# A change to a kernel

A Trainium2 kernel in Tile for eight cores. Each change is traced through the code before it is run; then its result is given, and at the end why.

## The inputs

From the reference program:

~~~python
D_MODEL = 2048
BATCH = 1
SEQ = 512
DEPTH = 1
N_MIXERS = 2
GRID_W = 64
N_HEADS = 16
HEAD_DIM = D_MODEL // N_HEADS
WIN_H_MAX = 8
WIN_W = 16
CONV_WIDTH = 31
D_FF = 4 * D_MODEL
N_CONV_LAYERS = (DEPTH + N_MIXERS - 1) // N_MIXERS
N_NA_LAYERS = DEPTH // N_MIXERS
NORM_EPS = 1e-5
kernel_name = "hybrid_conformer_natten_encoder"
_drawn_inputs = setup_float32
def setup_float32(seed: int = 0) -> dict:
    key = jax.random.key(0)
    ks = jax.random.split(key, 24)
    def nrm(k, shape, scale):
        return jax.random.normal(k, shape, jnp.float32) * scale
    d = D_MODEL
    return {
        "x": nrm(ks[0], (BATCH, SEQ, d), 1.0),
        "norm_mix_g": 1.0 + nrm(ks[1], (DEPTH, d), 0.02),
        "norm_ffn_g": 1.0 + nrm(ks[2], (DEPTH, d), 0.02),
        "final_norm_g": 1.0 + nrm(ks[3], (d,), 0.02),
        "conv_w_pw1": nrm(ks[4], (N_CONV_LAYERS, d, 2 * d), d ** -0.5),
        "conv_b_pw1": nrm(ks[5], (N_CONV_LAYERS, 2 * d), 0.02),
        "conv_w_dw": nrm(ks[6], (N_CONV_LAYERS, CONV_WIDTH, d), CONV_WIDTH ** -0.5),
        "conv_b_dw": nrm(ks[7], (N_CONV_LAYERS, d), 0.02),
        "conv_ln_g": 1.0 + nrm(ks[8], (N_CONV_LAYERS, d), 0.02),
        "conv_ln_b": nrm(ks[9], (N_CONV_LAYERS, d), 0.02),
        "conv_w_pw2": nrm(ks[10], (N_CONV_LAYERS, d, d), d ** -0.5),
        "conv_b_pw2": nrm(ks[11], (N_CONV_LAYERS, d), 0.02),
        "na_w_qkv": nrm(ks[12], (N_NA_LAYERS, d, 3 * d), d ** -0.5),
        "na_b_qkv": nrm(ks[13], (N_NA_LAYERS, 3 * d), 0.02),
        "na_rpb": nrm(ks[14], (N_NA_LAYERS, N_HEADS, 2 * WIN_H_MAX - 1, 2 * WIN_W - 1), 0.1),
        "na_w_o": nrm(ks[15], (N_NA_LAYERS, d, d), d ** -0.5),
        "na_b_o": nrm(ks[16], (N_NA_LAYERS, d), 0.02),
        "ffn_w_up": nrm(ks[17], (DEPTH, d, D_FF), d ** -0.5),
        "ffn_w_down": nrm(ks[18], (DEPTH, D_FF, d), D_FF ** -0.5),
    }
def setup_float32(seed=0):
    import zlib
    import numpy as np
    out = dict(_drawn_inputs(seed))
    spreads = {}
    factors = {'norm_mix_g': 4.394,
     'norm_ffn_g': 3.32,
     'final_norm_g': 8.683,
     'conv_b_pw1': 4.394,
     'conv_ln_g': 4.199,
     'conv_ln_b': 4.88,
     'conv_b_pw2': 3.203,
     'conv_b_dw': 7.13}
    for name, (base, spread) in spreads.items():
        noise = np.random.default_rng([zlib.crc32(name.encode()), seed]).standard_normal(out[name].shape)
        drawn = base * np.exp(spread * noise) if base else spread * noise
        out[name] = __import__('jax').numpy.asarray(drawn.astype(out[name].dtype))
    for name, factor in factors.items():
        out[name] = (out[name] * factor).astype(out[name].dtype)
    return out
def setup_inputs():
    return {k: jnp.asarray(v).astype(jnp.bfloat16) for k, v in setup_float32(0).items()}
~~~

## The kernel

This version passes the check below.

~~~python
from contextlib import ExitStack
import concourse.bass as bass
from concourse import masks, mybir
BF = mybir.dt.bfloat16
F32 = mybir.dt.float32
I32 = mybir.dt.int32
ALU = mybir.AluOpType
ACT = mybir.ActivationFunctionType
ENG = mybir.EngineType
AX = mybir.AxisListType
R8 = ("core_a", "core_b", "hbm")
G8 = [list(range(8))]
T, D, FF = 512, 2048, 8192
EPS = 1e-5
MAGIC = float(0x5F3759DF)
AO, AN = (0, 224), (224, 288)
LO, NT = (0, 208), (208, 304)
SBLK = ((0, 80), (0, 128, 176))
def input_shard_spec():
    return {
        "x": (None, None, R8),
        "norm_mix_g": (None, R8),
        "conv_w_dw": (None, None, R8),
        "conv_b_dw": (None, R8),
        "conv_ln_g": (None, R8),
        "conv_ln_b": (None, R8),
        "conv_w_pw2": (None, None, R8),
        "conv_b_pw2": (None, R8),
        "norm_ffn_g": (None, R8),
        "final_norm_g": (R8,),
        "ffn_w_up": (None, None, R8),
        "ffn_w_down": (None, None, R8),
    }
def kernel(tc, ins, outs):
    nc = tc.nc
    V, S, P, TE, SP = nc.vector, nc.scalar, nc.gpsimd, nc.tensor, nc.sync
    out = outs[0][0]
    x = ins["x"][0]
    sync_dep = mybir.DependencyInfo(mybir.DependencyClass.Sync, mybir.DependencyReason.DATA)
    def gate(dma, inst):
        tc.add_manual_dep(dma.ins, inst.ins.name, sync_dep, reason="paces a weights load")
    def rsqrt(pool, v, n, tag, scale=1.0, bias=0.0):
        hx = pool.tile([128, n], F32, name=f"hx_{tag}")
        y = pool.tile([128, n], F32, name=f"y_{tag}")
        t = pool.tile([128, n], F32, name=f"t_{tag}")
        if scale == 1.0 and bias == 0.0:
            z = v
        else:
            zt = pool.tile([128, n], F32, name=f"z_{tag}")
            z = zt[:]
            V.tensor_scalar(out=z, in0=v, scalar1=scale, scalar2=bias, op0=ALU.mult, op1=ALU.add)
        V.tensor_scalar(out=y[:].bitcast(I32), in0=z.bitcast(I32), scalar1=-0.5, scalar2=MAGIC, op0=ALU.mult, op1=ALU.add)
        V.tensor_scalar(out=hx[:], in0=v, scalar1=0.5 * scale, scalar2=0.5 * bias, op0=ALU.mult, op1=ALU.add)
        for _ in range(2):
            if n == 1:
                V.tensor_scalar(out=t[:], in0=y[:], scalar1=y[:, 0:1], scalar2=hx[:, 0:1], op0=ALU.mult, op1=ALU.mult)
            else:
                V.tensor_tensor(out=t[:], in0=y[:], in1=y[:], op=ALU.mult)
                V.tensor_tensor(out=t[:], in0=t[:], in1=hx[:], op=ALU.mult)
            V.scalar_tensor_tensor(out=y[:], in0=t[:], scalar=1.5, in1=y[:], op0=ALU.subtract, op1=ALU.mult)
        return y
    es = ExitStack()
    with es:
        per = es.enter_context(tc.sbuf_pool(name="per", bufs=1))
        wk = es.enter_context(tc.sbuf_pool(name="wk", bufs=2))
        psm = es.enter_context(tc.psum_pool(name="psm", bufs=4))
        pst = es.enter_context(tc.psum_pool(name="pst", bufs=2))
        psc = es.enter_context(tc.psum_pool(name="psc", bufs=2))
        up = [per.tile([128, 16, 256], BF, name=f"up{j}") for j in range(4)]
        dn = [per.tile([128, 8, 2, 256], BF, name=f"dn{j}") for j in range(4)]
        h_all = [[per.tile([128, 8, NT[h]], BF, name=f"ha{h}{c}") for c in range(2)] for h in range(2)]
        ss_all = per.tile([128, 8, 4], F32, name="ssa")
        hnat = per.tile([128, 4, 256], BF, name="hnat")
        r2sq = per.tile([128, 4], F32, name="r2sq")
        gfin = per.tile([128, 256], BF, name="gfin")
        ident = per.tile([128, 128], BF, name="ident")
        s_all = [None, [per.tile([128, 8, NT[1]], BF, name=f"sa1{c}") for c in range(2)]]
        st_all = [per.tile([128, 8, 2, 2 * len(SBLK[h])], F32, name=f"sta{h}") for h in range(2)]
        pw2 = per.tile([128, 16, 256], BF, name="pw2")
        xTr = per.tile([128, 2, 512], BF, name="xTr")
        xTbg = per.tile([128, 2, 512], BF, name="xTbg")
        hb = per.tile([128, 2, 512], BF, name="hb")
        identf = per.tile([128, 128], F32, name="identf")
        ones1 = per.tile([128, 1], BF, name="ones1")
        prm = per.tile([128, 12], F32, name="prm")
        bg5 = per.tile([128, 2], F32, name="bg5")
        bpg = per.tile([128, 2], F32, name="bpg")
        y = [per.tile([128, 2, NT[h]], BF, name=f"y{h}") for h in range(2)]
        sq = [per.tile([128, 2, NT[h]], BF, name=f"sq{h}") for h in range(2)]
        early = tc.sbuf_pool(name="early", bufs=1)
        ep = early.__enter__()
        s_all[0] = [ep.tile([128, 8, NT[0]], BF, name=f"sa0{c}") for c in range(2)]
        xs = [ep.tile([128, 2, 256], BF, name=f"xs{h}") for h in range(2)]
        xT = [[ep.tile([128, 8, AN[h]], BF, name=f"xT{h}{c}") for c in range(2)] for h in range(2)]
        xg = [ep.tile([128, 512], BF, name=f"xg{c}") for c in range(2)]
        ssx_all = ep.tile([128, 8, 4], F32, name="ssxa")
        rB = ep.tile([128, 512], F32, name="rB")
        w1 = [ep.tile([128, 8, 2, 256], BF, name=f"w1_{c}") for c in range(2)]
        MD = [ep.tile([128, 2, 36, 32], BF, name=f"MD{c}") for c in range(4)]
        U = ep.tile([128, 2, 4, 136], BF, name="U")
        onesr = ep.tile([128, 96], BF, name="onesr")
        wz = hb[:].rearrange("p m t -> p (m t)")[:, 0:512]
        grow = ep.tile([2, 128], BF, name="grow")
        prows = ep.tile([12, 128], BF, name="prows")
        wrow = ep.tile([62, 4, 32], BF, name="wrow")
        bd_row = ep.tile([1, 8, 32], BF, name="bd_row")
        bd2 = ep.tile([128, 8, 4, 32], BF, name="bd2")
        gm = ep.tile([128, 2], F32, name="gm")
        man = tc.manual_schedule(engines={ENG.PE, ENG.DVE, ENG.Activation, ENG.SP, ENG.Pool})
        man.__enter__()
        S.dma_start(out=grow[:], in_=ins["norm_mix_g"][0].rearrange("(c f) -> c f", f=128))
        for h in range(2):
            SP.dma_start(out=xs[h][:], in_=x[256 * h:256 * h + 256, :].rearrange("(b p) d -> p b d", p=128))
        pid = SP.partition_id()
        c0 = pid * 256
        masks.make_identity(nc, ident[:])
        wdv = ins["conv_w_dw"][0].rearrange("t (c j f) -> (t c) j f", c=2, j=4)
        def load_param(e, i):
            nm = ("conv_ln_g", "conv_ln_b", "conv_b_pw2", "norm_ffn_g")[i]
            e.dma_start(out=prows[4 + 2 * i:6 + 2 * i, :], in_=ins[nm][0].rearrange("(c f) -> c f", f=128))
        V.memset(wz, 0.0)
        warm = wk.tile([128, 1], F32, name="warm")
        V.memset(warm[:], 0.0)
        S.activation(warm[:], warm[:], ACT.Silu)
        load_param(S, 3)
        load_param(S, 2)
        S.dma_start(out=bd_row[:], in_=ins["conv_b_dw"].rearrange("o (c f) -> o c f", f=32))
        V.memset(U[:], 0.0)
        Tt = ep.tile([128, 2, 4, 36], BF, name="Tt")
        V.memset(Tt[:], 0.0)
        V.memset(ones1[:], 1.0)
        P.memset(bd2[:], 0.0)
        V.memset(onesr[:], 1.0)
        i32 = ep.tile([128, 32], BF, name="i32")
        for q in range(4):
            V.tensor_copy(i32[32 * q:32 * q + 32, :], ident[32 * q:32 * q + 32, 32 * q:32 * q + 32])
        V.tensor_copy(identf[:], ident[:])
        w1v = ins["conv_w_pw1"][0].rearrange("(r c p) (g n) -> p c r g n", c=2, p=128, g=2)
        def load_w1(c, rr, g, after=None):
            d = SP.dma_start(out=w1[c][:, 4 * rr:4 * rr + 4, g, :], in_=w1v[:, c, 4 * rr:4 * rr + 4, g, bass.ds(c0, 256)])
            if after is not None:
                gate(d, after)
        load_w1(0, 0, 1)
        b1 = ins["conv_b_pw1"][0].rearrange("(g n) -> g n", g=2)
        for g in range(2):
            SP.dma_start(out=prows[2 * g:2 * g + 2, :], in_=b1[g, bass.ds(c0, 256)].rearrange("(c f) -> c f", f=128))
        pw2v = ins["conv_w_pw2"][0].rearrange("(k p) n -> p k n", p=128)
        upv = ins["ffn_w_up"][0].rearrange("(k p) n -> p k n", p=128)
        dnv = ins["ffn_w_down"][0].rearrange("(r m p) n -> p r m n", p=128, m=8)
        pieces = []
        for q in range(4):
            ks = slice(4 * q, 4 * q + 4)
            pieces.append((pw2[:, ks, :], pw2v[:, ks, :]))
        for j in range(4):
            for q in range(4):
                ks = slice(4 * q, 4 * q + 4)
                pieces.append((up[j][:, ks, :], upv[:, ks, 256 * j:256 * j + 256]))
        for j in range(4):
            for m in range(2):
                for q in range(2):
                    rs = slice(4 * q, 4 * q + 4)
                    pieces.append((dn[j][:, rs, m, :], dnv[:, rs, 2 * j + m, :]))
        pieces.append((gfin[:], ins["final_norm_g"][:].unsqueeze(0).to_broadcast([128, 256])))
        def feed(after, n=1):
            for _ in range(min(n, len(pieces))):
                o, i = pieces.pop(0)
                gate(SP.dma_start(out=o, in_=i), after)
        pace = {"on": False, "cols": 0}
        def tick(inst, n):
            if pace["on"]:
                pace["cols"] += n
                if pace["cols"] >= 1500:
                    pace["cols"] = 0
                    feed(inst)
        b_a, b_g, ln_g, ln_b, b_p2, g_f = (prm[:, 2 * a:2 * a + 2] for a in range(6))
        def warm_pe(n):
            for _ in range(n):
                wp = psc.tile([128, 512], F32, name="bc")
                TE.matmul(wp[:], wz[:, 0:128], wz, start=True, stop=True)
        def mix_gain():
            pp = pst.tile([128, 2], BF, name="tr")
            TE.transpose(pp[:], grow[:], ident[0:2, 0:2])
            V.tensor_copy(gm[:], pp[:])
        def params():
            pp = pst.tile([128, 12], BF, name="tr")
            TE.transpose(pp[:], prows[:], ident[0:12, 0:12])
            S.copy(prm[:], pp[:])
            S.activation(bg5[:], pp[:, 2:4], ACT.Copy, scale=0.5)
        def taps():
            pw = psc.tile([32, 4, 62], F32, name="bc")
            for j in range(4):
                TE.matmul(pw[:, j, :], wrow[:, j, :], ident[0:62, 0:62], start=True, stop=True)
            for q in range(4):
                o = Tt[32 * q:32 * q + 32, :, :, 4 - q:35 - q].rearrange("p c j t -> p j t c")
                i = pw[:].rearrange("p j (t c) -> p j t c", c=2)
                V.tensor_scalar(out=o, in0=i, scalar1=0.5, scalar2=None, op0=ALU.mult)
            S.copy(bd2[0:1, :, :, :], bd_row[:].unsqueeze(2).to_broadcast([1, 8, 4, 32]))
        def tap_matrix(cj, e):
            c, j = cj // 2, 2 * (cj % 2)
            e.tensor_tensor(
                out=MD[cj][:], in0=i32[:].unsqueeze(1).unsqueeze(1).to_broadcast([128, 2, 36, 32]),
                in1=Tt[:, c, j:j + 2, :].unsqueeze(3).to_broadcast([128, 2, 36, 32]), op=ALU.mult)
        def x_half(h):
            tp = pst.tile([128, 2, 256], BF, name="tr")
            for c in range(2):
                for b in range(2):
                    TE.transpose(tp[:, c, 128 * b:128 * b + 128], xs[h][:, b, 128 * c:128 * c + 128], ident[:])
            return tp
        def x_half_out(h, tp):
            for c in range(2):
                l = V.tensor_scalar(out=xg[c][:, 256 * h:256 * h + 256], in0=tp[:, c, :], scalar1=gm[:, c:c + 1], scalar2=None, op0=ALU.mult)
                first = l if c == 0 else first
            S.copy(xTr[:, :, 256 * h:256 * h + 256], tp[:])
            return first
        def send(cc, sem, dst, src):
            inc = cc.remote_dma_broadcast_einops(dst, src, remote_sem=sem, repeat="R p f -> S p R f")
            cc.wait_inc(sem, inc, acquire=[dst])
        def x_stats(h):
            for b in range(2):
                scr = wk.tile([128, 256], BF, name="scr2", bufs=1)
                S.activation(scr[:], xs[h][:, b, :], ACT.Square, accum_out=ssx[:, 2 * h + b:2 * h + b + 1])
        def x_scale():
            v = wk.tile([128, 4], F32, name="xv")
            V.tensor_reduce(out=v[:], in_=ssx_all[:].rearrange("p r s -> p s r"), axis=AX.X, op=ALU.add)
            return rsqrt(wk, v[:], 4, "x", 1.0 / D, EPS)
        def x_scale_rows(r):
            bt = psc.tile([128, 512], F32, name="bc")
            for b in range(4):
                TE.transpose(bt[:, 128 * b:128 * b + 128], r[:, b:b + 1].to_broadcast([128, 128]), identf[:])
            S.copy(rB[:], bt[:])
        def proj_mm(a, h, g, co, c, first, last, rr=None):
            ps = a[2 * co + 1 - g]
            for r in (range(8) if rr is None else range(4 * rr, 4 * rr + 4)):
                l = TE.matmul(ps[:], w1[c][:, r, g, co * 128:co * 128 + 128], xT[h][c][:, r, :],
                              start=(first and r == 0), stop=(last and r == 7))
                tick(l, AN[h])
        def glu_gate(gp, h, co):
            tg = wk.tile([128, AN[h]], F32, name="tg")
            V.tensor_tensor(out=tg[:], in0=gp[:], in1=rB[:, AO[h]:AO[h] + AN[h]], op=ALU.mult)
            S.activation(tg[:], tg[:], ACT.Tanh, bias=bg5[:, co:co + 1], scale=0.5)
            return tg
        def glu_out(ap, h, co, th):
            ar = wk.tile([128, AN[h]], F32, name="ar")
            V.tensor_tensor(out=ar[:], in0=ap[:], in1=rB[:, AO[h]:AO[h] + AN[h]], op=ALU.mult)
            V.tensor_scalar(out=ar[:], in0=ar[:], scalar1=b_a[:, co:co + 1], scalar2=None, op0=ALU.add)
            n = AN[h] // 4
            un = wk.tile([128, 4, n], BF, name="un")
            V.scalar_tensor_tensor(out=un[:].rearrange("p q i -> p i q"), in0=th[:].rearrange("p (i q) -> p i q", q=4), scalar=1.0,
                                   in1=ar[:].rearrange("p (i q) -> p i q", q=4), op0=ALU.add, op1=ALU.mult)
            i0 = 4 + AO[h] // 4
            for j in range(4):
                for q in range(4):
                    o = U[32 * q:32 * q + 32, co, j, i0:i0 + n]
                    i = un[32 * j:32 * j + 32, q, :]
                    if q < 2:
                        V.tensor_copy(o, i)
                    else:
                        S.copy(o, i)
        def conv_mm(h, c):
            n = NT[h] // 4
            cv = [psm.tile([128, 2, n], F32, name="mm") for _ in range(2)]
            for j in range(4):
                TE.matmul(cv[j % 2][:, j // 2, :], bd2[:, 4 * c + j, :, :], onesr[:, 0:n], start=True, stop=False)
                for d in range(9):
                    o = LO[h] // 4 + d
                    last = TE.matmul(cv[j % 2][:, j // 2, :], MD[2 * c + j // 2][:, j % 2, 4 * d:4 * d + 4, :], U[:, c, j, o:o + n],
                                     start=False, stop=(d == 8))
                    tick(last, n)
            return cv
        def conv_out(h, c, cv):
            n = NT[h] // 4
            for j in range(4):
                js = slice(32 * j, 32 * j + 32)
                for p in range(4):
                    o = y[h][js, c, p * n:p * n + n]
                    i = cv[j % 2][96 - 32 * p:128 - 32 * p, j // 2, :]
                    if j % 2 == 0:
                        V.tensor_copy(o, i)
                    else:
                        S.copy(o, i)
                if j % 2:
                    js = slice(32 * j - 32, 32 * j + 32)
                    V.tensor_tensor(out=sq[h][js, c, :], in0=y[h][js, c, :], in1=y[h][js, c, :], op=ALU.mult)
        def stats(h, cc, sem):
            nb = len(SBLK[h])
            sp_ = pst.tile([128, 2, 2 * nb], F32, name="tr")
            for c in range(2):
                for i, src in enumerate((y[h], sq[h])):
                    for b, t0 in enumerate(SBLK[h]):
                        TE.matmul(sp_[:, c, nb * i + b:nb * i + b + 1], src[:, c, t0:t0 + 128], ones1[:], start=True, stop=True)
            ss = wk.tile([128, 2, 2 * nb], F32, name=f"stl{h}")
            V.tensor_scalar(out=ss[:], in0=sp_[:], scalar1=1.0 / D, scalar2=None, op0=ALU.mult)
            inc = cc.remote_dma_broadcast_einops(st_all[h][:], ss[:], remote_sem=sem, repeat="R p c f -> S p R c f")
            cc.wait_inc(sem, inc, acquire=[st_all[h][:]])
        def ln_stats(h):
            nb = len(SBLK[h])
            e = wk.tile([128, 2 * nb], F32, name=f"lnE{h}")
            first = V.tensor_reduce(out=e[:], in_=st_all[h][:].rearrange("p r c s -> p s (r c)"), axis=AX.X, op=ALU.add)
            v = wk.tile([128, nb], F32, name=f"lnV{h}")
            V.tensor_tensor(out=v[:], in0=e[:, 0:nb], in1=e[:, 0:nb], op=ALU.mult)
            V.tensor_tensor(out=v[:], in0=e[:, nb:2 * nb], in1=v[:], op=ALU.subtract)
            V.tensor_scalar(out=v[:], in0=v[:], scalar1=0.0, scalar2=EPS, op0=ALU.max, op1=ALU.add)
            r = rsqrt(wk, v[:], nb, f"ln{h}")
            mr = wk.tile([128, nb], F32, name=f"lnM{h}")
            V.tensor_tensor(out=mr[:], in0=e[:, 0:nb], in1=r[:], op=ALU.mult)
            return r, mr
        def ln_apply(h, r, mr, cc, sems):
            bc = []
            for src in (r, mr):
                bt = psc.tile([128, NT[1]], F32, name="bc")
                for b, t0 in enumerate(SBLK[h]):
                    TE.transpose(bt[:, t0:t0 + 128], src[:, b:b + 1].to_broadcast([128, 128]), identf[:])
                bc.append(bt)
            for c in range(2):
                t1 = wk.tile([128, NT[h]], F32, name="t1")
                V.tensor_tensor(out=t1[:], in0=y[h][:, c, :], in1=bc[0][:, 0:NT[h]], op=ALU.mult)
                V.tensor_tensor(out=t1[:], in0=t1[:], in1=bc[1][:, 0:NT[h]], op=ALU.subtract)
                sl = wk.tile([128, NT[h]], BF, name="sl")
                S.activation(sl[:], t1[:], ACT.Silu, bias=ln_b[:, c:c + 1], scale=ln_g[:, c:c + 1])
                send(cc, sems[c], s_all[h][c][:], sl[:])
        def pw2_stage(h, cc, sems):
            lo, hi = LO[h], LO[h] + NT[h]
            def tok(ap):
                return ap.rearrange("d (i p) -> d p i", p=4)
            def pos(ap):
                return ap.rearrange("d (p i) -> d p i", p=4)
            ps = [psm.tile([128, NT[h]], F32, name="mm") for _ in range(2)]
            for m in range(2):
                for c in range(2):
                    for r in range(8):
                        l = TE.matmul(ps[m][:], pw2[:, 2 * r + c, 128 * m:128 * m + 128], s_all[h][c][:, r, :],
                                      start=(c == 0 and r == 0), stop=(c == 1 and r == 7))
                        tick(l, NT[h])
                hg = wk.tile([128, NT[h]], BF, name="hg")
                V.scalar_tensor_tensor(out=tok(hg[:]), in0=pos(ps[m][:]), scalar=g_f[:, m:m + 1], in1=tok(xTbg[:, m, lo:hi]),
                                       op0=ALU.mult, op1=ALU.add)
                send(cc, sems[m], h_all[h][m][:], hg[:])
            for m in range(2):
                V.scalar_tensor_tensor(out=tok(hb[:, m, lo:hi]), in0=pos(ps[m][:]), scalar=b_p2[:, m:m + 1], in1=tok(xTr[:, m, lo:hi]),
                                       op0=ALU.add, op1=ALU.add)
        def h_natural(b, ssl):
            tp = pst.tile([128, 256], BF, name="tr")
            for m in range(2):
                TE.transpose(tp[:, 128 * m:128 * m + 128], hb[:, m, 128 * b:128 * b + 128], ident[:])
            V.tensor_copy(hnat[:, b, :], tp[:])
            scr = wk.tile([128, 256], BF, name="scr2", bufs=1)
            S.activation(scr[:], tp[:], ACT.Square, accum_out=ssl[:, b:b + 1])
        def x_residual():
            V.tensor_tensor(out=bpg[:], in0=b_p2, in1=g_f, op=ALU.mult)
            for m in range(2):
                S.activation(xTbg[:, m, :], xTr[:, m, :], ACT.Identity, bias=bpg[:, m:m + 1], scale=g_f[:, m:m + 1])
        def up_mm(h, m, c, ps):
            for r in range(8):
                l = TE.matmul(ps[:], up[m // 2][:, 2 * r + c, 128 * (m % 2):128 * (m % 2) + 128], h_all[h][c][:, r, :],
                              start=(c == 0 and r == 0), stop=(c == 1 and r == 7))
            return l
        def up_out(h, ps):
            rl = wk.tile([128, NT[h]], BF, name="rl")
            S.activation(rl[:], ps[:], ACT.Relu)
            fs = wk.tile([128, NT[h]], BF, name="fs", bufs=4)
            V.tensor_tensor(out=fs[:], in0=rl[:], in1=rl[:], op=ALU.mult)
            return fs
        def up_tile(h):
            return psm.tile([128, NT[h]], F32, name="mm")
        ssx = wk.tile([128, 4], F32, name="ssx")
        with tc.collective(replica_groups=G8, sems=11, stream="a",
                           shared_outs=[t[:] for hh in xT for t in hh] + [t[:] for t in s_all[0] + h_all[0]]
                           + [t[:] for t in st_all] + [ssx_all[:]]) as cc:
            sm = cc.sems
            P.dma_start(out=wrow[:], in_=wdv)
            for i in range(2):
                load_param(P, i)
            warm_pe(5)
            mix_gain()
            x_stats(0)
            l = x_half_out(0, x_half(0))
            for rr, g in ((0, 0), (1, 1), (1, 0)):
                load_w1(0, rr, g, l)
            for rr in range(2):
                for g in (1, 0):
                    load_w1(1, rr, g)
            send(cc, sm[0], xT[0][0][:], xg[0][:, AO[0]:AO[0] + AN[0]])
            x_stats(1)
            send(cc, sm[2], ssx_all[:], ssx[:])
            send(cc, sm[1], xT[0][1][:], xg[1][:, AO[0]:AO[0] + AN[0]])
            tp1 = x_half(1)
            warm_pe(3)
            taps()
            warm_pe(4)
            tap_matrix(2, P)
            tap_matrix(0, V)
            x_half_out(1, tp1)
            send(cc, sm[3], xT[1][0][:], xg[0][:, AO[1]:AO[1] + AN[1]])
            send(cc, sm[4], xT[1][1][:], xg[1][:, AO[1]:AO[1] + AN[1]])
            tap_matrix(3, P)
            a = [psm.tile([128, AN[0]], F32, name="mm") for _ in range(4)]
            for rr in range(2):
                for g in (1, 0):
                    for co in range(2):
                        proj_mm(a, 0, g, co, 0, True, False, rr)
            r = x_scale()
            tap_matrix(1, V)
            x_scale_rows(r)
            params()
            pace["on"] = True
            for co in range(2):
                for rr in range(2):
                    for g in (1, 0):
                        proj_mm(a, 0, g, co, 1, False, True, rr)
            def proj(co, g):
                ps = psm.tile([128, AN[1]], F32, name="mm")
                proj_mm({2 * co + 1 - g: ps}, 1, g, co, 0, True, False)
                proj_mm({2 * co + 1 - g: ps}, 1, g, co, 1, False, True)
                return ps
            glu_out(a[1], 0, 0, glu_gate(a[0], 0, 0))
            cv0 = conv_mm(0, 0)
            glu_out(a[3], 0, 1, glu_gate(a[2], 0, 1))
            conv_out(0, 0, cv0)
            ga = proj(0, 1)
            cv1 = conv_mm(0, 1)
            conv_out(0, 1, cv1)
            th = glu_gate(ga, 1, 0)
            aa = psm.tile([128, AN[1]], F32, name="mm")
            proj_mm({1: aa}, 1, 0, 0, 0, True, False)
            stats(0, cc, sm[5])
            x_residual()
            proj_mm({1: aa}, 1, 0, 0, 1, False, True)
            glu_out(aa, 1, 0, th)
            r, mr = ln_stats(0)
            ga = proj(1, 1)
            ln_apply(0, r, mr, cc, sm[6:8])
            th = glu_gate(ga, 1, 1)
            pace["on"] = False
            aa = proj(1, 0)
            glu_out(aa, 1, 1, th)
            cv0 = conv_mm(1, 0)
            conv_out(1, 0, cv0)
            pace["on"] = True
            pw2_stage(0, cc, sm[8:10])
            pace["on"] = False
            cv1 = conv_mm(1, 1)
            conv_out(1, 1, cv1)
            ups = [up_tile(0), up_tile(0)]
            up_mm(0, 0, 0, ups[0])
            stats(1, cc, sm[10])
        early.__exit__(None, None, None)
        fpool = es.enter_context(tc.sbuf_pool(name="fpool", bufs=1))
        f = [fpool.tile([128, 8, 512], BF, name=f"f{m}") for m in range(8)]
        fin = [up[b][:].rearrange("p k n -> p (k n)")[:, 0:2064].bitcast(F32).rearrange("p (r f) -> p r f", r=8) for b in range(4)]
        with tc.collective(replica_groups=G8, sems=21, stream="b",
                           shared_outs=[t[:] for t in f] + [ss_all[:]]
                           + [t[:] for t in s_all[1] + h_all[1]]) as cc:
            sm = cc.sems
            def send_f(h, m, fs):
                send(cc, sm[h * 8 + m], f[m][:, :, LO[h]:LO[h] + NT[h]], fs[:])
            up_mm(0, 1, 0, ups[1])
            for m in range(8):
                if m < 2:
                    u = ups[m]
                else:
                    u = up_tile(0)
                    up_mm(0, m, 0, u)
                if m == 3:
                    ln_apply(1, r, mr, cc, sm[17:19])
                l = up_mm(0, m, 1, u)
                send_f(0, m, up_out(0, u))
                if m in (0, 1, 6, 7):
                    feed(l, 1)
                if m == 0:
                    r, mr = ln_stats(1)
                if m == 5:
                    pw2_stage(1, cc, sm[19:21])
            ssl = wk.tile([128, 4], F32, name="ssl")
            ups = [up_tile(1), up_tile(1)]
            for m in range(2):
                up_mm(1, m, 0, ups[m])
            for m in range(8):
                if m < 2:
                    u = ups[m]
                else:
                    u = up_tile(1)
                    up_mm(1, m, 0, u)
                l = up_mm(1, m, 1, u)
                send_f(1, m, up_out(1, u))
                feed(l, 1 if m < 6 else len(pieces))
                if m < 4:
                    h_natural(m, ssl)
                if m == 3:
                    send(cc, sm[16], ss_all[:], ssl[:])
            V.tensor_reduce(out=r2sq[:], in_=ss_all[:].rearrange("p r s -> p s r"), axis=AX.X, op=ALU.add)
            V.tensor_scalar(out=r2sq[:], in0=r2sq[:], scalar1=1.0 / D, scalar2=EPS, op0=ALU.mult, op1=ALU.add)
            V.reciprocal(r2sq[:], r2sq[:])
        epst = wk.tile([128, 1], F32, name="epst")
        V.memset(epst[:], EPS)
        root = wk.tile([128, 1], F32, name="root")
        S.activation(root[:], epst[:], ACT.Sqrt)
        fin3 = [up[3][:].rearrange("p k n -> p (k n)")[:, 2048 * i:2048 * i + 1024].bitcast(F32).rearrange("p (r f) -> p r f", r=8)
                for i in range(2)]
        sf3 = per.tile([128, 8, 2], F32, name="sf3")
        with tc.collective(replica_groups=G8, sems=6, stream="a", shared_outs=fin[0:3] + fin3 + [sf3[:]]) as cc:
            sm = cc.sems
            def inv_rms(ss):
                sf = wk.tile([128, 1], F32, name="sf")
                V.tensor_reduce(out=sf[:], in_=ss, axis=AX.X, op=ALU.add)
                rt = wk.tile([128, 1], F32, name="rt")
                S.activation(rt[:], sf[:], ACT.Sqrt, bias=epst[:, 0:1], scale=1.0 / D)
                rf = wk.tile([128, 1], F32, name="rf")
                V.reciprocal(rf[:], rt[:])
                return rf
            def down(ps, b, lo, hi):
                for m in range(8):
                    for r in range(8):
                        TE.matmul(ps[:], f[m][:, r, 128 * b:128 * b + 128], dn[m // 2][:, r, m % 2, lo:hi],
                                  start=(m == 0 and r == 0), stop=(m == 7 and r == 7))
            for b in range(3):
                ps = psm.tile([128, 256], F32, name="mm")
                down(ps, b, 0, 256)
                h2 = wk.tile([128, 256], F32, name="h2")
                V.scalar_tensor_tensor(out=h2[:], in0=ps[:], scalar=r2sq[:, b:b + 1], in1=hnat[:, b, :],
                                       op0=ALU.mult, op1=ALU.add)
                msg = wk.tile([128, 129], F32, name="msg")
                scr = wk.tile([128, 256], BF, name="scr2", bufs=1)
                S.activation(scr[:], h2[:], ACT.Square, accum_out=msg[:, 128:129])
                V.tensor_tensor(out=msg[:, 0:128].bitcast(BF), in0=h2[:], in1=gfin[:], op=ALU.mult)
                send(cc, sm[b], fin[b], msg[:])
                rf = inv_rms(fin[b][:, :, 128:129].rearrange("p r s -> p s r"))
                ot = pw2[:, 8 * (b % 2):8 * (b % 2) + 8, :]
                ov = out[128 * b:128 * b + 128, :].rearrange("p (r f) -> p r f", r=8)
                V.tensor_scalar(out=ot, in0=fin[b][:, :, 0:128].bitcast(BF), scalar1=rf[:, 0:1], scalar2=None, op0=ALU.mult)
                SP.dma_start(out=ov, in_=ot)
            b = 3
            sq3 = wk.tile([128, 2], F32, name="sq3")
            for hf in range(2):
                lo, hi = 128 * hf, 128 * hf + 128
                ps = psm.tile([128, 128], F32, name="mm")
                down(ps, b, lo, hi)
                h2 = wk.tile([128, 128], F32, name="h2")
                V.scalar_tensor_tensor(out=h2[:], in0=ps[:], scalar=r2sq[:, b:b + 1], in1=hnat[:, b, lo:hi],
                                       op0=ALU.mult, op1=ALU.add)
                scr = wk.tile([128, 256], BF, name="scr2", bufs=1)
                S.activation(scr[:, 0:128], h2[:], ACT.Square, accum_out=sq3[:, hf:hf + 1])
                msg = wk.tile([128, 64], F32, name="msg3")
                V.tensor_tensor(out=msg[:].bitcast(BF), in0=h2[:], in1=gfin[:, lo:hi], op=ALU.mult)
                if hf == 1:
                    send(cc, sm[5], sf3[:], sq3[:])
                send(cc, sm[3 + hf], fin3[hf], msg[:])
            rf = inv_rms(sf3[:].rearrange("p r s -> p (r s)"))
            ot = pw2[:, 8 * (b % 2):8 * (b % 2) + 8, :]
            ov = out[128 * b:128 * b + 128, :].rearrange("p (r f) -> p r f", r=8)
            V.tensor_scalar(out=ot[:, :, 0:128], in0=fin3[0].bitcast(BF), scalar1=rf[:, 0:1], scalar2=None, op0=ALU.mult)
            V.tensor_scalar(out=ot[:, 0:4, 128:256], in0=fin3[1][:, 0:4, :].bitcast(BF), scalar1=rf[:, 0:1], scalar2=None, op0=ALU.mult)
            S.activation(ot[:, 4:8, 128:256], fin3[1][:, 4:8, :].bitcast(BF), ACT.Copy, scale=rf[:, 0:1])
            SP.dma_start(out=ov[:, 0:4, :], in_=ot[:, 0:4, :])
            S.dma_start(out=ov[:, 4:8, :], in_=ot[:, 4:8, :])
        man.__exit__(None, None, None)
~~~

## The check

Each version is built for the chip and then run in the instruction-level simulator with its race detector on. The run must end, and the outputs must be finite and agree with the reference within bounds. A version can fail by a data race, a semaphore race, a deadlock, NaN or inf, wrong values, a read of memory that it has not written, or a refusal by the build. The simulator fills memory that was never written with NaN and refuses most reads of bytes that still belong to an earlier tile. Tile gives a tile its slot at its first write; tiles of one tag take their slots in the order in which the code first writes them, while other ready work may be reordered; a deadlock over slots is found when the kernel is built.

## Change 1, to the kernel above

~~~diff
--- before.py
+++ after.py
@@ -108,9 +108,9 @@
         gm = ep.tile([128, 2], F32, name="gm")
         man = tc.manual_schedule(engines={ENG.PE, ENG.DVE, ENG.Activation, ENG.SP, ENG.Pool})
         man.__enter__()
+        for h in range(2):
+            S.dma_start(out=xs[h][:], in_=x[256 * h:256 * h + 256, :].rearrange("(b p) d -> p b d", p=128))
         S.dma_start(out=grow[:], in_=ins["norm_mix_g"][0].rearrange("(c f) -> c f", f=128))
-        for h in range(2):
-            SP.dma_start(out=xs[h][:], in_=x[256 * h:256 * h + 256, :].rearrange("(b p) d -> p b d", p=128))
         pid = SP.partition_id()
         c0 = pid * 256
         masks.make_identity(nc, ident[:])
@@ -141,6 +141,7 @@
             if after is not None:
                 gate(d, after)
         load_w1(0, 0, 1)
+        load_w1(0, 0, 0)
         b1 = ins["conv_b_pw1"][0].rearrange("(g n) -> g n", g=2)
         for g in range(2):
             SP.dma_start(out=prows[2 * g:2 * g + 2, :], in_=b1[g, bass.ds(c0, 256)].rearrange("(c f) -> c f", f=128))
@@ -326,6 +327,8 @@
                 return ap.rearrange("d (p i) -> d p i", p=4)
             ps = [psm.tile([128, NT[h]], F32, name="mm") for _ in range(2)]
             for m in range(2):
+                if m == 1:
+                    pace["on"] = False
                 for c in range(2):
                     for r in range(8):
                         l = TE.matmul(ps[m][:], pw2[:, 2 * r + c, 128 * m:128 * m + 128], s_all[h][c][:, r, :],
@@ -374,7 +377,7 @@
             mix_gain()
             x_stats(0)
             l = x_half_out(0, x_half(0))
-            for rr, g in ((0, 0), (1, 1), (1, 0)):
+            for rr, g in ((1, 1), (1, 0)):
                 load_w1(0, rr, g, l)
             for rr in range(2):
                 for g in (1, 0):
@@ -400,13 +403,14 @@
                         proj_mm(a, 0, g, co, 0, True, False, rr)
             r = x_scale()
             tap_matrix(1, V)
-            x_scale_rows(r)
-            params()
             pace["on"] = True
             for co in range(2):
                 for rr in range(2):
                     for g in (1, 0):
                         proj_mm(a, 0, g, co, 1, False, True, rr)
+                    if co == 0 and rr == 0:
+                        x_scale_rows(r)
+                        params()
             def proj(co, g):
                 ps = psm.tile([128, AN[1]], F32, name="mm")
                 proj_mm({2 * co + 1 - g: ps}, 1, g, co, 0, True, False)
@@ -417,27 +421,30 @@
             glu_out(a[3], 0, 1, glu_gate(a[2], 0, 1))
             conv_out(0, 0, cv0)
             ga = proj(0, 1)
+            pace["on"] = False
             cv1 = conv_mm(0, 1)
             conv_out(0, 1, cv1)
-            th = glu_gate(ga, 1, 0)
-            aa = psm.tile([128, AN[1]], F32, name="mm")
-            proj_mm({1: aa}, 1, 0, 0, 0, True, False)
+            th0 = glu_gate(ga, 1, 0)
+            aa0 = psm.tile([128, AN[1]], F32, name="mm")
+            proj_mm({1: aa0}, 1, 0, 0, 0, True, False)
             stats(0, cc, sm[5])
+            pace["on"] = True
             x_residual()
-            proj_mm({1: aa}, 1, 0, 0, 1, False, True)
-            glu_out(aa, 1, 0, th)
+            proj_mm({1: aa0}, 1, 0, 0, 1, False, True)
             r, mr = ln_stats(0)
             ga = proj(1, 1)
+            aa = psm.tile([128, AN[1]], F32, name="mm")
+            proj_mm({3: aa}, 1, 0, 1, 0, True, False)
             ln_apply(0, r, mr, cc, sm[6:8])
+            pace["on"] = False
+            proj_mm({3: aa}, 1, 0, 1, 1, False, True)
+            glu_out(aa0, 1, 0, th0)
             th = glu_gate(ga, 1, 1)
-            pace["on"] = False
-            aa = proj(1, 0)
             glu_out(aa, 1, 1, th)
             cv0 = conv_mm(1, 0)
             conv_out(1, 0, cv0)
             pace["on"] = True
             pw2_stage(0, cc, sm[8:10])
-            pace["on"] = False
             cv1 = conv_mm(1, 1)
             conv_out(1, 1, cv1)
             ups = [up_tile(0), up_tile(0)]
@@ -464,7 +471,7 @@
                     ln_apply(1, r, mr, cc, sm[17:19])
                 l = up_mm(0, m, 1, u)
                 send_f(0, m, up_out(0, u))
-                if m in (0, 1, 6, 7):
+                if m in (0, 1, 2, 6, 7):
                     feed(l, 1)
                 if m == 0:
                     r, mr = ln_stats(1)
~~~

### Trace

1. The diff, hunk by hunk.
 - H1: the two `xs[h]` loads move from `SP` to `S`, ahead of `grow`.
 - H2 and H4: `load_w1(0, 0, 0)` becomes ungated and earlier. The gated list shrinks to `((1, 1), (1, 0))`.
 - H3: inside `pw2_stage`, `pace["on"] = False` is set at `m == 1`.
 - H5: `x_scale_rows(r)` and `params()` move into the second projection loop, after `co == 0 and rr == 0`. They use PSUM tags "bc" and "tr".
 - H6: pacing goes off around `conv_mm(0, 1)` and the first half of `aa0`. Names become `th0`/`aa0`, `glu_out(aa0, 1, 0, th0)` moves after `ln_apply(0, ...)`, and `proj(1, 0)` is written out as two `proj_mm` calls on `aa`. Pacing goes off after `ln_apply`.
 - H7: the explicit `feed(l, 1)` of stream b also happens at `m == 2`.

2. H1. `xs[h]` is read by `x_half` and `x_stats`, both written later in the code. The same `rearrange` fills the same tile, and an HWDGE queue on ACT is as legal as one on SP. The Trainium skill (DMA: Bandwidth & Descriptors) lists plain DMAs from both. The load precedes every read in program order, so Tile orders it by its semaphore.

3. H2 and H4. Are all eight `w1` blocks still loaded? For c=0: (0,1) and (0,0) ungated, (1,1) and (1,0) gated on `l`. For c=1: four from the double loop. That makes eight, all before the first `proj_mm`. `l` is still assigned by `x_half_out(0, ...)` before its use.

4. H5. `glu_gate` reads `rB` and `bg5`, and `glu_out` reads `b_a`. All three are written by `x_scale_rows` and `params`, which still precede `glu_out(a[1], 0, 0, glu_gate(a[0], 0, 0))`. The transposes sit between matmuls of open groups in `a`, so could their start flags clear those groups' bits? "bc" and "tr" tiles come from other pools, and PSUM tiles are padded to a bank, so the banks differ. The groups keep accumulating.

5. H6, slots of tag "mm", four in all. `a` takes four; `glu_out` on a[0]/a[1] frees two for `cv0`. After a[2]/a[3] are consumed and `conv_out(0, 0, cv0)` has run, `ga` takes one and `cv1` two. `ga` is then read by `th0 = glu_gate(ga, 1, 0)`. After that `aa0`, the new `ga` and `aa` are live: three. `conv_mm(1, 0)` needs two, and its request comes after `glu_out(aa0, ...)`, `glu_gate(ga, 1, 1)` and `glu_out(aa, ...)` in the code. None of those waits on that convolution. Tag "tg" has two slots for `th0` and `th`. No cycle appears.

6. H6, indices. `proj_mm` picks `a[2 * co + 1 - g]`: for co=1, g=0 that is key 3, matching `{3: aa}`; for co=0, g=0 it is key 1, matching `{1: aa0}`. Each gets `first` with c=0 and `last` with c=1. U columns 60 to 131 of channel half 0 are written by `glu_out(aa0, 1, 0, th0)` before `conv_mm(1, 0)` reads columns 52 to 135. The margin columns 132 to 135 hold the zeros of `V.memset(U[:], 0.0)`.

7. H3, H6, H7: pacing. The pieces are not merely delayed: `feed` pops from a list, so a DMA that has not been fed does not exist yet when a later matmul is traced. Does each weight block get its DMA before its reader in program order? The list is pw2 at 0–3, up[0] at 4–7, up[1] at 8–11, up[2] at 12–15, up[3] at 16–19, dn at 20–35, gfin at 36. The rule is one piece whenever `cols` reaches 1500, then a reset to 0.

8. Counting the new version.
 - c=1 loop: 32 matmuls of 224; a feed each 7 (1568). Four feeds, residue 4×224 = 896.
 - `conv_mm(0, 0)`: 36 ticks of 52. 896+12×52 = 1520, feed 5; 24 left give 1248.
 - `proj(0, 1)`: 16 ticks of 288. 1248+288 = 1536, feed 6; then six ticks each (1728) for feeds 7 and 8; three left give 864.
 - Off: `conv_mm(0, 1)` and the c=0 half of `aa0` add nothing.
 - On: c=1 half of `aa0`, 8 ticks. 864+3×288 = 1728, feed 9; five left give 1440.
 - `proj(1, 1)`: first tick 1728, feed 10; feeds 11 and 12; three left give 864.
 - c=0 half of `aa`: third tick 1728, feed 13; five left give 1440.
 - Off for the c=1 half of `aa` and for `conv_mm(1, 0)`.
 - `pw2_stage(0)`, m=0: 16 ticks of 208. 1440+208 = 1648, feed 14; eight more (1664), feed 15; seven left give 1456.
 - m=1: `pace["on"] = False`, no tick counts. Nothing turns it on again.
 So 15 pieces, 0 through 14, have been issued when stream a ends.

9. As a calibration, the earlier version by the same arithmetic: 8 feeds through `proj(0, 1)` (residue 864), 9 in `conv_mm(0, 1)` (residue 1196), 11 and 12 through the two halves of `aa`, 15 through `proj(1, 1)` with residue 0, then four in `pw2_stage(0)`: 19. Feed at m=0 made it 20, exactly pieces 0 to 19, well before m=6. The count model agrees with a passing kernel.

10. Stream b in the new version. `up_mm(0, 0, ...)` and `up_mm(0, 1, ...)` read up[0], fed. `feed(l, 1)` at m=0 issues piece 15 (last of up[2]), at m=1 piece 16, at m=2 piece 17. m=2, 3 read up[1], m=4, 5 read up[2]: both complete. No feed occurs at m=3, 4, 5, and `pw2_stage(1, ...)` at m=5 runs with pacing off.

11. At m=6, `up_mm(0, 6, 0, u)` reads `up[m // 2]` = up[3] at `2 * r + c` for r = 0..7, thus blocks 0, 2, ..., 14. Only pieces 16 and 17 (blocks 0–3 and 4–7) have been issued: 18 in total. Pieces 18 and 19, blocks 8–15, are still in `pieces`. `up_mm(0, 6, 1, u)` reads odd blocks up to 15, and only afterwards does `feed(l, 1)` issue piece 18. m=7 reads the same blocks, with piece 19 issued only after its matmuls.

12. Could something else have written those bytes? up[3] lies in pool `per` with one buffer and its own tag; `fin3` aliases it only in the third collective, far later. No memset touches it. Waiting cannot help either: the loads come after the reads in program order, so Tile would make the loads wait for the reads.

13. The rest of the list: `feed(l, 1 if m < 6 else len(pieces))` drains everything by the last trips of the h=1 loop, so dn and gfin are in place for `down`, and up[3] is complete for h=1.

14. Forecast. The orderings, slots and operands of H1, H2, H4 and H5 close. The fault is the pacing arithmetic: feeding falls from 19 to 15, and the one extra feed at m=2 recovers too little. On every schedule the h=0 up projection at m=6 should read blocks 8–15 of up[3] before any write. The memory holds the simulator's NaN fill there, so NaN would be the consequence, but the first fault is the read of unwritten SBUF.

Verdict before the run: it reads memory that it has not written, or goes out of bounds (chance of passing: 4 in 100).

### Result

The version read memory that it had not written, or went out of bounds.

~~~text
concourse.bass_interp.WorkerFailure: Worker process crashed during simulation: 1 (exit code 1), 3 (exit code 1), 4 (exit code 1), 7 (exit code 1), 8 (exit code 1)
Worker 1 raised RuntimeError: Attempt to read data for sbuf tensor up3_112 (id: 9) accessed memory that's uninitialized
(The other workers' errors are in this exception's `raised`, and on stderr.)
~~~

## Trying a fix

Steps 8 and 11 found this fault. Worker 1's `up3_112` is `up[3]`: with pieces 0 to 17 issued, `up_mm(0, 6, 0, u)` reads blocks 8, 10, 12 and 14, which pieces 18 and 19 fill. Two more feeds after m=2 and before m=6 supply them.

~~~diff
--- before.py
+++ after.py
@@ -472,5 +472,5 @@
                 l = up_mm(0, m, 1, u)
                 send_f(0, m, up_out(0, u))
-                if m in (0, 1, 2, 6, 7):
+                if m in (0, 1, 2, 3, 4, 6, 7):
                     feed(l, 1)
                 if m == 0:
~~~

The feeds at m=0 to 4 issue pieces 15 to 19, so all sixteen blocks of `up[3]` are loaded in program order before m=6; `up[2]` is complete from m=0. The change's pacing stays. The two loads wait only on earlier work and take no new space, so no cycle arises. The h=1 loop still drains the list. What remains is a fault in the moved projections that the early read hid; the trace's slot and index counts speak against it. Chance of passing: 91 in 100.

The patched version passed the check.

The pass confirms the cause and cures the fault on the simulator; the patched version was not run on a chip. Pieces 18 and 19 are now issued in the trips m=3 and m=4. The order of the list is unchanged; pieces 20 to 27, all `dn` loads, are issued one or two trips earlier than in the failing version. None of the change is given up. A `feed(l, 3)` at m=2 would give the same count. No run tested the hunks of change 1 one by one.

## Why change 1 failed

Tile derives its waits from program order, so it cannot order a read after a write that comes later in the code. A load still in `pieces` has no instruction for a reader to wait on. Before the change, only the count of `feed` calls protected these reads. On a chip, the matmuls would consume stale SBUF bytes and spoil `f[6]` and `f[7]` (not run).

The trace in hindsight. The forecast of the trace was right. Steps 8, 10 and 11 decided it, and they hold: a recount gives the same 15 pieces in stream a and 18 before m = 6. The result bears out step 12: nothing else had written those bytes of `up[3]`. The failure came during simulation, so the build had found no deadlock over slots, as step 5 held. The failing run alone does not settle all the checks of steps 2 to 6. The patched version keeps those lines and passed, so the check found no fault in them together. No step rested on left-out lines or a guess.

To carry over. Where loads are popped from a list by a counter of traced work, any change that switches the counter off or moves the work needs a recount of which piece has been issued before each reader in program order.
